# A change to a kernel

A Trainium2 kernel in Tile. Each change is traced through the code before it is run; then its result is given, and at the end why.

## The inputs

From the reference program:

~~~python
D_MODEL = 1024
BATCH = 1
SEQ = 256
DEPTH = 1
N_MIXERS = 4
NORM_EPS = 1e-6
NEG_INF = -1e30
F32 = jnp.float32
MOBA_HEADS = 16
MOBA_HEAD_DIM = D_MODEL // MOBA_HEADS
MOBA_BLOCK = 256
MOBA_TOPK = 3
MOBA_Q_CHUNK = 16
RWKV_HEAD_DIM = 64
RWKV_HEADS = D_MODEL // RWKV_HEAD_DIM
RWKV_DECAY_LORA = 64
RWKV_AAA_LORA = 64
RWKV_GATE_LORA = 160
RWKV_GN_EPS = 64e-5
RWKV_N_MIX = 6
SSD_D_INNER = 2 * D_MODEL
SSD_HEAD_DIM = 64
SSD_HEADS = SSD_D_INNER // SSD_HEAD_DIM
SSD_GROUPS = 4
SSD_STATE = 128
SSD_CONV = 4
SSD_CHUNK = 128
SSD_CONV_DIM = SSD_D_INNER + 2 * SSD_GROUPS * SSD_STATE
SSD_IN_DIM = SSD_D_INNER + SSD_CONV_DIM + SSD_HEADS
SSD_NORM_EPS = 1e-5
CONF_KERNEL = 31
CONF_LN_EPS = 1e-5
D_FF = 2816
FFN_CONV = 3
HEAD_DIM = 64
N_SB_HEADS = 8
N_FOX_HEADS = 8
SB_WIDTH = N_SB_HEADS * HEAD_DIM
FOX_WIDTH = N_FOX_HEADS * HEAD_DIM
MIX_WIDTH = SB_WIDTH + FOX_WIDTH
IN_WIDTH = 3 * SB_WIDTH + 3 * FOX_WIDTH + N_FOX_HEADS
BLOCK_Q = 128
N_MOD = 9
EPS = 1e-6
def setup_inputs(seed=0):
    out = dict(first_inputs(seed))
    for name, value in second_inputs(seed + 1).items():
        if name != "x":
            out[name + "_2"] = value
    return out
def setup_inputs(seed=0):
    import zlib
    import numpy as np
    out = dict(_drawn_inputs(seed))
    spreads = {}
    factors = {'norm_mix': 6.647,
     'norm_ffn': 3.605,
     'ffn_conv_b': 6.878,
     'b_mod_2': 3.667,
     'g_ffn1_2': 6.365,
     'g_mix_2': 4.587,
     'g_q_2': 8.0,
     'g_k_2': 8.0,
     'g_ffn2_2': 7.975}
    for name, (base, spread) in spreads.items():
        noise = np.random.default_rng([zlib.crc32(name.encode()), seed]).standard_normal(out[name].shape)
        drawn = base * np.exp(spread * noise) if base else spread * noise
        out[name] = jnp.asarray(drawn.astype(out[name].dtype))
    for name, factor in factors.items():
        out[name] = (out[name] * factor).astype(out[name].dtype)
    return out
~~~

## The kernel

This version passes the check below. Parts that the changes do not touch are left out, as marked.

~~~python
from contextlib import ExitStack
import numpy as np
import concourse.bass as bass
import concourse.tile as tile
from concourse import mybir
from concourse.masks import make_identity
from concourse._compat import with_exitstack
F32 = mybir.dt.float32
# ... lines 9 to 14 stand in the diff
KT = D // P
NJ = 2816 // P
NPAIR = 8
PC = 1024
# ... lines 19 to 43 stand in the diff
for _n, _w in (("nm", 8), ("nf", 8), ("nfin", 8), ("g1", 8), ("gm", 8), ("g2", 8), ("bmod", 72),
               ("gq", 4), ("gk", 4), ("cw0", 44), ("cw1", 44), ("cw2", 44), ("cb", 44), ("bf", 1)):
    VEC[_n] = (_off, _w)
    _off += _w
NVEC = _off
@with_exitstack
def block_kernel(ctx: ExitStack, tc: tile.TileContext, xT, vec, crep, wstream, wf, wmod, out):
    nc = tc.nc
    act, dve, pool, pe = nc.scalar, nc.vector, nc.gpsimd, nc.tensor
    const = ctx.enter_context(tc.tile_pool(name="const", bufs=1))
    work = ctx.enter_context(tc.tile_pool(name="work", bufs=2))
    wpool = ctx.enter_context(tc.tile_pool(name="wpool", bufs=3))
    psum = ctx.enter_context(tc.tile_pool(name="psum", bufs=4, space=bass.MemoryType.PSUM))
    uid = [0]
    def nm(s):
        uid[0] += 1
# ... lines 60 to 71 stand in the diff
        pe.matmul(o, lhsT, rhs, start=start, stop=stop, skip_group_check=True)
    def mm3(o, sh, sl, mh, ml, start=False, stop=False):
        mm(o, sh, mh, start=start)
# ... lines 75 to 125 stand in the diff
        return const.tile([P, 1536], dt, tag=tag, name=nm(tag), bufs=1)
    vh, vl = [None, None], [None, None]
    def v_alloc():
        for i in range(2):
            for lst, tag in ((vh, "va" if i == 0 else "vb"), (vl, "vc" if i == 0 else "vd")):
                lst[i] = big(tag, F32R).rearrange("p (t a f) -> p t a f", t=2, a=4)
                pool.memset(f32(lst[i][:, :, :, 64:128]), 0.0)
    ident = const.tile([P, P], F32, tag="ident", name="ident")
    make_identity(nc, ident)
    identr = const.tile([P, P], F32R, tag="identr", name="identr")
    dve.tensor_copy(identr, ident)
    ones = const.tile([P, P], F32, tag="ones", name="ones")
# ... lines 138 to 142 left out
    for o in (0, 256):
        pool.affine_select(out=cmask[:, o : o + P], in_=cmask[:, o : o + P], compare_op=ALU.is_ge,
                           fill=BIG, base=0, pattern=[[-1, P]], channel_multiplier=1)
    tmp = wt(384)
    pool.memset(tmp, 0.0)
    for o in (0, 256):
        pool.affine_select(out=tmp[:, o : o + P], in_=tmp[:, o : o + P], compare_op=ALU.is_gt,
                           fill=-BIG, base=0, pattern=[[1, P]], channel_multiplier=-1)
    smask = const.tile([P, 384], F32R, tag="smask", name="smask")
# ... lines 152 to 154 left out
    pool.affine_select(out=tmp2[:, 0:P], in_=tmp2[:, 0:P], compare_op=ALU.is_ge,
                       fill=0.0, base=0, pattern=[[-1, P]], channel_multiplier=1)
    ntri = const.tile([P, 256], F32R, tag="ntri", name="ntri")
    dve.tensor_copy(ntri, tmp2)
    ctri = const.tile([P, 256], F32, tag="ctri", name="ctri")
    pool.memset(ctri, 1.0)
    pool.affine_select(out=ctri[:, 0:P], in_=ctri[:, 0:P], compare_op=ALU.is_ge,
                       fill=0.0, base=0, pattern=[[1, P]], channel_multiplier=-1)
    hsel = const.tile([P, 2], F32, tag="hsel", name="hsel")
    pool.memset(hsel, 1.0)
    pool.affine_select(out=hsel[:, 0:1], in_=hsel[:, 0:1], compare_op=ALU.is_ge,
# ... lines 166 to 184 stand in the diff
    mstate = {"loaded": 0, "done": 0}
    def mod_start():
        cst["c"] = big("vd", F32)[:, 0:D]
        act.dma_start(cst["c"], crep)
        act.activation(cst["c"], cst["c"], AF.Silu)
    def mod_load(to):
        while mstate["loaded"] < min(to, 72):
            i = mstate["loaded"]
            raw[("m", i)] = big(("va", "vb", "vc")[i % 3], F32)[:, 0:D]
            nc.sync.dma_start(raw[("m", i)], wmod[:, i])
            mstate["loaded"] += 1
    def mod_steps(k):
        for _ in range(k):
            i = mstate["done"]
            if i >= 72:
                return
            mod_load(i + 3)
            dve.scalar_tensor_tensor(out=raw[("m", i)], in0=raw[("m", i)], scalar=1.0, in1=cst["c"],
                                     op0=ALU.mult, op1=ALU.mult, accum_out=modacc[:, i : i + 1])
            mstate["done"] += 1
    gm = {}
    def mod_vectors(s, gname):
        o = 24 * s
        dve.tensor_tensor(out=mod[:, o : o + 16], in0=modacc[:, o : o + 16],
                          in1=vcol("bmod", o, 16), op=ALU.add)
        a = const.tile([P, 8], F32, tag=f"ga{s}", name=f"ga{s}")
        dve.scalar_tensor_tensor(out=a, in0=mod[:, o + 8 : o + 16], scalar=1.0, in1=vcol(gname, 0, 8),
                                 op0=ALU.add, op1=ALU.mult)
        gm[s] = (a, mod[:, o : o + 8])
    def mod_gate(s, f):
        o = 24 * s + 16
        dve.tensor_tensor(out=mod[:, o : o + 8], in0=modacc[:, o : o + 8],
                          in1=vcol("bmod", o, 8), op=ALU.add)
        g = const.tile([P, 8], F32, tag=f"gate{s}", name=f"gate{s}")
        dve.tensor_scalar(g, mod[:, o : o + 8], 1.0, f, op0=ALU.add, op1=ALU.mult)
        return g
    def sumsq(b, col, k, scale=1.0):
        sq = wt(T)
        act.activation(sq, x[:, k], AF.Square, scale=scale)
        for i in range(2):
            mm(b[:, col + i : col + i + 1], sq[:, i * P : (i + 1) * P], ones[:, 0:1],
# ... lines 226 to 243 stand in the diff
            dve.scalar_tensor_tensor(out=t, in0=x[:, k], scalar=g[:, k : k + 1], in1=row,
                                     op0=ALU.mult, op1=ALU.mult)
            if shift is None:
                act.copy(hh[:, k], t)
                dve.tensor_tensor(out=hl[:, k], in0=t, in1=f32(hh[:, k]), op=ALU.subtract)
            else:
# ... lines 250 to 267 stand in the diff
            o = acc[m // 2][:, (m % 2) * T : (m % 2) * T + T]
            c = slice(m * P, (m + 1) * P)
            mm3(o, wh[:, c], wl[:, c], ah, al, start=(first and m % 2 == 0), stop=last)
    def two_tiles(b, pa, pb):
        ws = (weights(pa), weights(pb))
        for k in range(KT):
            c = slice(k * P, (k + 1) * P)
# ... lines 275 to 286 stand in the diff
                for s in range(2):
                    act.activation(cc[:, s], b[:, s * T : (s + 1) * T], AF.Identity,
                                   bias=vcol("cb", s * NJ + j), scale=vcol("cw2", s * NJ + j))
                for s in range(2):
                    for tap in (1, 2):
                        dve.scalar_tensor_tensor(
                            out=cc[:, s, tap:], in0=b[:, s * T : (s + 1) * T - tap],
                            scalar=vcol(f"cw{2 - tap}", s * NJ + j), in1=cc[:, s, tap:],
                            op0=ALU.mult, op1=ALU.add)
                act.activation(sg, cc[:, 0], AF.Silu)
                dve.tensor_tensor(out=a, in0=sg, in1=cc[:, 1], op=ALU.mult)
            else:
                act.activation(sg, b[:, 0:T], AF.Silu)
                dve.tensor_tensor(out=a, in0=b[:, T : 2 * T], in1=sg, op=ALU.mult)
            act.copy(ah, a)
            dve.tensor_tensor(out=al, in0=a, in1=f32(ah), op=ALU.subtract)
            per_unit(j)
            if pend is not None:
# ... lines 305 to 312 stand in the diff
            wh, wl = weights((w, "v", 4 * c + i))
            for kk in range(2):
                k = 2 * i + kk
                r = slice(kk * 512, (kk + 1) * 512)
                for t in range(2):
                    o = bs[t]
                    tk = slice(t * P, (t + 1) * P)
                    mm(o, hh[:, k, tk], wh[:, r], start=(k == 0))
                    mm(o, hh[:, k, tk], wl[:, r])
                    mm(o, hl[:, k, tk], wh[:, r], stop=(k == KT - 1))
        for t in range(2):
            src = bs[t].rearrange("p (a s f) -> p a s f", a=4, s=2)
            for s in range(2):
                oh = vh[c][:, t, :, s * 128 : s * 128 + 64]
                ol = vl[c][:, t, :, s * 128 : s * 128 + 64]
                act.copy(oh, src[:, :, s])
                dve.tensor_tensor(out=ol, in0=src[:, :, s], in1=f32(oh), op=ALU.subtract)
    def qk_tiles(w, p):
        b = bank()
# ... lines 332 to 339 stand in the diff
        act.copy(qh[:, 1], b[:, T : 2 * T])
        dve.scalar_tensor_tensor(out=ql[:, 0], in0=b[:, 0:T], scalar=scale, in1=f32(qh[:, 0]),
                                 op0=ALU.mult, op1=ALU.subtract)
        dve.tensor_tensor(out=ql[:, 1], in0=b[:, T : 2 * T], in1=f32(qh[:, 1]), op=ALU.subtract)
        return qh, ql
    def qk_normed(b, fp, gq, gk):
        sq, qk = wt(), wt()
        act.activation(sq, b, AF.Square)
        act.copy(qk, b)
        s = bank()
        for c in range(4):
            mm(s[:, 2 * c : 2 * c + 2], sq[:, c * P : (c + 1) * P], hsel, start=(c == 0), stop=True)
        u = work.tile([P, 8], F32, tag="hu", name=nm("hu"))
        dve.tensor_scalar(u, s[:, 0:8], 1.0 / 64, EPS, op0=ALU.mult, op1=ALU.add)
        r = work.tile([P, 8], F32, tag="hr", name=nm("hr"))
        pool.tensor_tensor(out=r, in0=u, in1=mhalf, op=ALU.pow)
        re = wt().rearrange("p (c f) -> p c f", c=8)
# ... lines 357 to 364 stand in the diff
                                     op0=ALU.mult, op1=ALU.mult)
        qh, ql = qk_tile_pair()
        act.copy(qh.rearrange("p a b -> p (a b)"), qk)
        dve.tensor_tensor(out=ql.rearrange("p a b -> p (a b)"), in0=qk,
                          in1=f32(qh.rearrange("p a b -> p (a b)")), op=ALU.subtract)
# ... lines 370 to 386 stand in the diff
            mm(b[:, P:384], fk, ftr[:, 0:T], stop=True)
        sm = wt(384)
        mn = work.tile([P, 2], F32, tag="mn", name=nm("mn"), bufs=4)
        for t, (o, n) in enumerate(((0, P), (P, T))):
            dve.tensor_tensor_reduce(sm[:, o : o + n], b[:, o : o + n], cmask[:, o : o + n], 1.0, 3.0e38,
                                     ALU.add, ALU.min, mn[:, t : t + 1])
        if fq is not None:
            mz = work.tile([P, 2], F32, tag="mz", name=nm("mz"), bufs=4)
            pool.tensor_tensor(out=mz, in0=mn, in1=fq, op=ALU.subtract)
            mn = work.tile([P, 2], F32, tag="mn2", name=nm("mn2"), bufs=4)
            pool.tensor_tensor(out=mn, in0=mz, in1=fq, op=ALU.add)
        pr = wt(384)
        sums = work.tile([P, 2], F32, tag="sums", name=nm("sums"), bufs=4)
        for t, (o, n) in enumerate(((0, P), (P, T))):
            act.activation(pr[:, o : o + n], sm[:, o : o + n], AF.Exp, bias=mn[:, t : t + 1], scale=-1.0,
                           accum_out=sums[:, t : t + 1])
        rs = work.tile([P, 2], F32, tag="rs", name=nm("rs"), bufs=4)
        dve.reciprocal(rs, sums)
        for t, (o, n) in enumerate(((0, P), (P, T))):
# ... lines 406 to 412 stand in the diff
        return split384(b[:, 0:384])
    def split384(src):
        ph, pl = rt(), rt()
# ... lines 416 to 444 stand in the diff
    def attend(pts, pair):
        c, a = pair // 4, pair % 4
# ... lines 447 to 477 stand in the diff
        act.copy(wfh, wfs)
        dve.tensor_tensor(out=wfl, in0=wfs, in1=f32(wfh), op=ALU.subtract)
        b = bank()
        for k in range(KT):
            mm3(b[0:8, 0:T], wfh[:, k], wfl[:, k], hh[:, k], hl[:, k], start=(k == 0), stop=(k == KT - 1))
        y = work.tile([8, T], F32, tag="fy", name="fy", bufs=1)
        e = work.tile([8, T], F32, tag="fe", name="fe", bufs=1)
        bf = vcol("bf")[0:8]
        act.activation(e, b[0:8, 0:T], AF.Abs, bias=bf)
        dve.tensor_scalar(y, b[0:8, 0:T], bf, 0.0, op0=ALU.add, op1=ALU.min)
        act.activation(e, e, AF.Exp, scale=-1.0)
        act.activation(e, e, AF.Ln, bias=1.0)
# ... lines 490 to 496 left out
        mm(f[:, 0:8], ctri[:, 0:P], lf40[:, 0, 0:8], start=True, stop=True)
        mm(f[:, 8:16], ctri[:, P:T], lf40[:, 0, 0:8])
        mm(f[:, 8:16], ctri[:, 0:P], lf40[:, 1, 0:8], stop=True)
        fq = work.tile([P, 2, 8], F32, tag="fq", name="fq", bufs=1)
        dve.tensor_copy(fq.rearrange("p i h -> p (i h)"), f[:, 0:16])
        g = bank()
        mm(g[0:40, 0:T], lf40[:, 0], ctri, start=True)
        mm(g[0:40, P:T], lf40[:, 1], ctri[:, 0:P], stop=True)
        th = work.tile([40, T], F32R, tag="fth", name="fth", bufs=1)
        act.copy(th, g[0:40, 0:T])
# ... lines 507 to 592 stand in the diff
    return w[:, c0 : c0 + P].reshape(KT, P, P).transpose(1, 0, 2).reshape(P, PC)
def layout(inputs):
    g = {k: np.asarray(v) for k, v in inputs.items()}
    xT = np.ascontiguousarray(g["x"][0].T.reshape(KT, P, T).transpose(1, 0, 2))
    cw = g["ffn_conv_w"][0]
    bf = np.zeros((P, 1), np.float32)
    bf[0:8, 0] = g["b_f_2"][0]
    vec = np.concatenate(
# ... lines 601 to 603 left out
        axis=1)
# ... lines 605 to 615 left out
    def piece(pc):
        w, kind, i = pc
        if w == "a":
            if kind == "v":
                return vpiece(wqkv, 2 * D + 512 * (i // 4), i % 4)
            if kind == "o":
                return wo[i * P : (i + 1) * P]
            return _cols(wqkv, (0 if kind == "q" else D) + i * P)
        if w == "b":
            if kind == "v":
                return vpiece(win, 1024 + 1536 * (i // 4), i % 4)
            h = SB_FOX[i]
            if kind == "o":
                return wo2[h * P : (h + 1) * P]
            base = (0 if kind == "q" else 512) + (h * P if h < 4 else 1536 + (h - 4) * P)
            return _cols(win, base)
        gate, up, down = ff[w]
        if kind == "d":
# ... lines 634 to 644 stand in the diff
def kernel(**inputs):
    import concourse.bacc as _bacc
    import concourse.tile as _tile
    from concourse import mybir as _mybir
    from concourse.bass_utils import run_bass_kernel_spmd as _run
    nc = _bacc.Bacc("TRN2", target_bir_lowering=False, num_devices=1)
    arrays, args = {}, []
    for name, a in layout(inputs).items():
        arrays[f"in_{name}_dram"] = a
        args.append(nc.dram_tensor(f"in_{name}_dram", a.shape, _mybir.dt.from_np(a.dtype), kind="ExternalInput").ap())
    args.append(nc.dram_tensor("out_0_dram", (P, KT, T), _mybir.dt.float32, kind="ExternalOutput").ap())
# ... lines 656 to 660 left out
~~~

## The check

Each version is built for the chip and then run in the instruction-level simulator with its race detector on. The run must end, and the outputs must be finite and agree with the reference within bounds. A version can fail by a data race, a semaphore race, a deadlock, NaN or inf, wrong values, a read of memory that it has not written, or a refusal by the build. The simulator fills memory that was never written with NaN and refuses most reads of bytes that still belong to an earlier tile. Tile gives a tile its slot at its first write; tiles of one tag take their slots in the order in which the code first writes them, while other ready work may be reordered; a deadlock over slots is found when the kernel is built. The race detector takes semaphore waits and drains, with what follows from them, as order. Queue order serves between TensorE's matmuls and transposes, except in the row-tile case below; on another engine it does not order a compute instruction's write after an earlier compute instruction's read, whatever the distance. It also counts as data races, when nothing orders them, two engines on one PSUM bank and 32-partition quadrant, reads included; two matmuls from different row tiles of one tiling mode into one bank and quadrant; and two Pool instructions in which different Q7 cores both read or both write the same 16 partitions, the cores being counted from each operand's start partition. A wait on an engine's compute instruction covers its earlier compute instructions. Most reads of SBUF or PSUM bytes last written under another tensor's name are refused, padding included.

## Change 1, to the kernel above

~~~diff
--- before.py
+++ after.py
@@ -9,6 +9,7 @@
 F32R = mybir.dt.float32r
 AF = mybir.ActivationFunctionType
 ALU = mybir.AluOpType
+AX = mybir.AxisListType
 P = 128
 T = 256
 D = 1024
@@ -19,25 +20,25 @@
 EPS = 1e-6
 BIG = float(2.0**100)
 def _stream():
-    groups = []
+    s = []
     for w in ("a", "b"):
-        groups.append([(w, "q", 0), (w, "k", 0)])
-        groups.append([(w, "v", i) for i in range(2)])
-        groups.append([(w, "v", i) for i in range(2, 4)])
-        for p in range(1, NPAIR):
-            groups.append([(w, "q", p), (w, "k", p)] + ([(w, "o", p - 2)] if p > 1 else []))
-            if p == (3 if w == "a" else 2):
-                groups.append([(w, "v", i) for i in range(4, 6)])
-                groups.append([(w, "v", i) for i in range(6, 8)])
-        groups.append([(w, "o", NPAIR - 2), (w, "o", NPAIR - 1)])
+        qk = [[(w, "q", p), (w, "k", p)] for p in range(NPAIR)]
+        s += qk[0] + qk[1] + [(w, "v", i) for i in range(4)]
+        for p in range(2, NPAIR):
+            s += qk[p]
+            if p == V1_AT[w] + 2:
+                s += [(w, "v", i) for i in range(4, 8)]
+        s += [(w, "o", p) for p in range(NPAIR)]
         for f in ("0", "1") if w == "a" else ("2",):
-            groups.append([(f, "g", 0), (f, "u", 0)])
+            s += [(f, "g", 0), (f, "u", 0)]
             for j in range(1, NJ):
-                groups.append([(f, "g", j), (f, "u", j), (f, "d", j - 1)])
-            groups.append([(f, "d", NJ - 1)])
-    return groups
-GROUPS = _stream()
-NPIECES = sum(len(g) for g in GROUPS)
+                s += [(f, "g", j), (f, "u", j), (f, "d", j - 1)]
+            s.append((f, "d", NJ - 1))
+    return s
+V1_AT = {"a": 2, "b": 0}
+PIECES = _stream()
+NPIECES = len(PIECES)
+PER_LOAD = 2
 SB_FOX = [0, 4, 1, 5, 2, 6, 3, 7]
 VEC = {}
 _off = 0
@@ -60,12 +61,14 @@
         return f"{s}_{uid[0]}"
     def bank():
         return psum.tile([P, 512], F32, tag="rot", name=nm("rot"), bufs=4)
+    def acc_bank(i):
+        return psum.tile([P, 512], F32, tag=f"acc{i}", name=nm("acc"), bufs=1)
     def accs():
-        return [psum.tile([P, 512], F32, tag=f"acc{i}", name=nm("acc"), bufs=1) for i in range(4)]
+        return [acc_bank(i) for i in range(4)]
     def wt(n=512):
-        return work.tile([P, 512], F32, tag="w", name=nm("w"), bufs=10)[:, 0:n]
+        return work.tile([P, 512], F32, tag="w", name=nm("w"), bufs=8)[:, 0:n]
     def rt(n=384):
-        return work.tile([P, 384], F32R, tag="r", name=nm("r"), bufs=14)[:, 0:n]
+        return work.tile([P, 384], F32R, tag="r", name=nm("r"), bufs=12)[:, 0:n]
     def f32(ap):
         return ap.bitcast(F32)
     def mm(o, lhsT, rhs, start=False, stop=False):
@@ -75,51 +78,42 @@
         mm(o, sh, ml)
         mm(o, sl, mh, stop=stop)
     x = const.tile([P, KT, T], F32, tag="x", name="x")
-    act.dma_start(x[:, 0:4], xT[:, 0:4])
-    act.dma_start(x[:, 4:8], xT[:, 4:8])
+    for i in range(4):
+        act.dma_start(x[:, 2 * i : 2 * i + 2], xT[:, 2 * i : 2 * i + 2])
     vecs = const.tile([P, NVEC], F32, tag="vecs", name="vecs")
     act.dma_start(vecs, vec)
     def vcol(name, i=0, n=1):
         o = VEC[name][0] + i
         return vecs[:, o : o + n]
-    pieces = [pc for g in GROUPS for pc in g]
-    group_of, first_of = {}, []
-    n = 0
-    for gi, g in enumerate(GROUPS):
-        first_of.append(n)
-        for pc in g:
-            group_of[pc] = gi
-            n += 1
-    index_of = {pc: i for i, pc in enumerate(pieces)}
+    index_of = {pc: i for i, pc in enumerate(PIECES)}
     raw, hi, lo = {}, {}, {}
-    LOAD_AHEAD, SPLIT_AHEAD = 2, 5
+    LOAD_AHEAD, SPLIT_AHEAD = 6, 4
     state = {"loaded": 0, "split": 0}
-    def load_to(g):
-        while state["loaded"] <= min(g, len(GROUPS) - 1):
-            gi = state["loaded"]
-            k = len(GROUPS[gi])
-            t = wpool.tile([P, 3 * PC], F32, tag="w32", name=nm("w32"), bufs=3)
-            s = first_of[gi] * PC
-            nc.sync.dma_start(t[:, : k * PC], wstream[:, s : s + k * PC])
-            for i, pc in enumerate(GROUPS[gi]):
-                raw[pc] = t[:, i * PC : (i + 1) * PC]
-            state["loaded"] += 1
+    def load_to(i):
+        while state["loaded"] <= min(i, NPIECES - 1):
+            n = state["loaded"]
+            k = min(PER_LOAD, NPIECES - n)
+            t = wpool.tile([P, PER_LOAD * PC], F32, tag="w32", name=nm("w32"), bufs=4)
+            nc.sync.dma_start(t[:, : k * PC], wstream[:, n * PC : (n + k) * PC])
+            for i_ in range(k):
+                raw[PIECES[n + i_]] = t[:, i_ * PC : (i_ + 1) * PC]
+            state["loaded"] += k
     def split_to(i):
         while state["split"] <= min(i, NPIECES - 1):
-            pc = pieces[state["split"]]
-            load_to(group_of[pc])
-            h = wpool.tile([P, PC], F32R, tag="wh", name=nm("wh"), bufs=7)
-            l = wpool.tile([P, PC], F32R, tag="wl", name=nm("wl"), bufs=7)
+            pc = PIECES[state["split"]]
+            load_to(state["split"])
+            h = wpool.tile([P, PC], F32R, tag="wh", name=nm("wh"), bufs=6)
+            l = wpool.tile([P, PC], F32R, tag="wl", name=nm("wl"), bufs=6)
             act.copy(h, raw[pc])
             dve.tensor_tensor(out=l, in0=raw[pc], in1=f32(h), op=ALU.subtract)
             hi[pc], lo[pc] = h, l
             state["split"] += 1
     def weights(pc):
         i = index_of[pc]
-        load_to(group_of[pc] + LOAD_AHEAD)
+        load_to(i + LOAD_AHEAD)
         split_to(i + SPLIT_AHEAD)
         return hi[pc], lo[pc]
-    load_to(1)
+    load_to(3)
     wfs = const.tile([P, KT, 8], F32, tag="wfs", name="wfs")
     act.dma_start(wfs, wf)
     def big(tag, dt):
@@ -166,19 +160,20 @@
                        fill=0.0, base=63, pattern=[[0, 1]], channel_multiplier=-1)
     pool.affine_select(out=hsel[:, 1:2], in_=hsel[:, 1:2], compare_op=ALU.is_ge,
                        fill=0.0, base=-64, pattern=[[0, 1]], channel_multiplier=1)
-    fself = big("va", F32)[:, 0:1024].rearrange("p (h q) -> p h q", h=8)
-    pool.memset(fself, 0.0)
+    fsel = const.tile([P, 8], F32R, tag="fsel", name="fsel")
+    tmp3 = wt(8)
+    pool.memset(tmp3, 0.0)
     for b in (0, -32):
-        pool.affine_select(out=fself, in_=fself, compare_op=ALU.not_equal, fill=1.0, base=b,
-                           pattern=[[-1, 8], [0, P]], channel_multiplier=1)
-    fsel = const.tile([P, 8, P], F32R, tag="fsel", name="fsel")
-    dve.tensor_copy(fsel, fself)
+        pool.affine_select(out=tmp3, in_=tmp3, compare_op=ALU.not_equal, fill=1.0, base=b,
+                           pattern=[[-1, 8]], channel_multiplier=1)
+    dve.tensor_copy(fsel, tmp3)
     ftr = const.tile([P, T], F32R, tag="ftr", name="ftr")
     pool.memset(f32(ftr), 0.0)
     lf40 = const.tile([P, 2, 40], F32, tag="lf40", name="lf40")
     pool.memset(lf40, 0.0)
     hh = const.tile([P, KT, T], F32R, tag="hh", name="hh")
     hl = const.tile([P, KT, T], F32R, tag="hl", name="hl")
+    osto = const.tile([P, 2, NPAIR, T], F32R, tag="osto", name="osto")
     modacc = const.tile([P, 72], F32, tag="modacc", name="modacc")
     mod = const.tile([P, 72], F32, tag="mod", name="mod")
     cst = {}
@@ -226,18 +221,26 @@
                start=(k == 0 and i == 0 and col == 0), stop=(k == KT - 1))
     def spread(rs):
         dg = wt(T).rearrange("p (i q) -> p i q", i=2)
-        for i in range(2):
-            dve.tensor_scalar(dg[:, i], ident, rs[:, i : i + 1], None, op0=ALU.mult)
         r = bank()
         for i in range(2):
-            mm(r[:, i * P : (i + 1) * P], ones, dg[:, i], start=(i == 0), stop=True)
-        return r[:, 0:T]
+            dve.tensor_scalar(dg[:, i], ones, rs[:, i : i + 1], None, op0=ALU.mult)
+            pe.transpose(r[:, i * P : (i + 1) * P], dg[:, i], ident)
+        row = work.tile([P, T], F32, tag="row", name=nm("row"))
+        act.copy(row, r[:, 0:T])
+        return row
     def rstd(s):
         u = work.tile([P, 2], F32, tag="nu", name=nm("nu"))
         dve.tensor_scalar(u, s, 1.0 / D, EPS, op0=ALU.mult, op1=ALU.add)
         r = work.tile([P, 2], F32, tag="nr", name=nm("nr"))
         pool.tensor_tensor(out=r, in0=u, in1=mhalf[:, 0:2], op=ALU.pow)
         return r
+    def raw_tiles(g):
+        for k in range(KT):
+            raw_tile(k, g)
+    def raw_tile(k, g):
+        act.activation(hh[:, k], x[:, k], AF.Copy, scale=g[:, k : k + 1])
+        dve.scalar_tensor_tensor(out=hl[:, k], in0=x[:, k], scalar=g[:, k : k + 1], in1=f32(hh[:, k]),
+                                 op0=ALU.mult, op1=ALU.subtract)
     def apply_norm(row, g, shift):
         for k in range(KT):
             t = wt(T)
@@ -250,18 +253,61 @@
                 act.activation(hh[:, k], t, AF.Identity, bias=shift[:, k : k + 1])
                 dve.scalar_tensor_tensor(out=hl[:, k], in0=t, scalar=shift[:, k : k + 1],
                                          in1=f32(hh[:, k]), op0=ALU.add, op1=ALU.subtract)
-    def norm(g, shift=None):
+    def shift_pair(shift):
+        if shift is None:
+            return None
+        sp = const.tile([P, KT, 2], F32R, tag="shp", name=nm("shp"))
+        act.copy(sp[:, :, 0], shift)
+        dve.tensor_tensor(out=sp[:, :, 1], in0=shift, in1=f32(sp[:, :, 0]), op=ALU.subtract)
+        return sp
+    def shift_product(sp, pa, pb):
+        if sp is None:
+            return None
         b = bank()
-        for k in range(KT):
-            sumsq(b, 0, k)
-        apply_norm(spread(rstd(b[:, 0:2])), g, shift)
-    def add_to_x(acc, m, gate):
-        a = acc[m // 2][:, (m % 2) * T : (m % 2) * T + T]
-        if gate is None:
-            dve.tensor_tensor(out=x[:, m], in0=a, in1=x[:, m], op=ALU.add)
-        else:
-            dve.scalar_tensor_tensor(out=x[:, m], in0=a, scalar=gate[:, m : m + 1], in1=x[:, m],
-                                     op0=ALU.mult, op1=ALU.add)
+        for s, pc in enumerate((pa, pb)):
+            wh, wl = weights(pc)
+            o = b[:, 2 * s : 2 * s + 2]
+            for k in range(KT):
+                c = slice(k * P, (k + 1) * P)
+                mm(o, wh[:, c], sp[:, k], start=(s == 0 and k == 0))
+                mm(o, wl[:, c], sp[:, k], stop=(k == KT - 1))
+        cs = work.tile([P, 2], F32, tag="cs", name=nm("cs"))
+        dve.tensor_reduce(cs, b[:, 0:4].rearrange("p (s c) -> p s c", s=2), axis=AX.X, op=ALU.add)
+        return cs
+    def late_norm(b, row, cs):
+        u = wt()
+        for s in range(2):
+            dve.tensor_tensor(out=u[:, s * T : (s + 1) * T], in0=b[:, s * T : (s + 1) * T], in1=row, op=ALU.mult)
+        if cs is not None:
+            for s in range(2):
+                dve.tensor_scalar(u[:, s * T : (s + 1) * T], u[:, s * T : (s + 1) * T], cs[:, s : s + 1], None,
+                                  op0=ALU.add)
+        return u
+    def begin(g, shift, units, row_fn=None):
+        sp = shift_pair(shift)
+        cs = [shift_product(sp, *u) for u in units]
+        if row_fn is None:
+            b = bank()
+            for k in range(KT):
+                sumsq(b, 0, k)
+            row_fn = lambda: spread(rstd(b[:, 0:2]))
+        bs = [bank(), bank()]
+        two_tiles(bs[0], *units[0])
+        row = row_fn()
+        two_tiles(bs[1], *units[1])
+        apply_norm(row, g, shift)
+        return [late_norm(b, row, c) for b, c in zip(bs, cs)]
+    def add_to_x(acc, gate, then=None):
+        for m in range(KT):
+            a = acc[m // 2][:, (m % 2) * T : (m % 2) * T + T]
+            if gate is None:
+                dve.tensor_tensor(out=x[:, m], in0=a, in1=x[:, m], op=ALU.add)
+            else:
+                dve.scalar_tensor_tensor(out=x[:, m], in0=a, scalar=gate[:, m : m + 1], in1=x[:, m],
+                                         op0=ALU.mult, op1=ALU.add)
+            if m % 2 and then is not None:
+                then(m - 1)
+                then(m)
     def proj_back(acc, pc, ah, al, first, last):
         wh, wl = weights(pc)
         for m in range(KT):
@@ -275,12 +321,16 @@
             for s in range(2):
                 mm3(b[:, s * T : (s + 1) * T], ws[s][0][:, c], ws[s][1][:, c], hh[:, k], hl[:, k],
                     start=(k == 0 and s == 0), stop=(k == KT - 1))
-    def ffn(f, gate_fn, per_unit):
+    def ffn(f, g, shift, per_unit, row_fn=None):
+        us = begin(g, shift, [((f, "g", j), (f, "u", j)) for j in range(2)], row_fn)
         acc = accs()
         pend = None
         for j in range(NJ):
-            b = bank()
-            two_tiles(b, (f, "g", j), (f, "u", j))
+            if j < 2:
+                b = us[j]
+            else:
+                b = bank()
+                two_tiles(b, (f, "g", j), (f, "u", j))
             a, sg, ah, al = wt(T), wt(T), rt(T), rt(T)
             if f == "0":
                 cc = wt().rearrange("p (s t) -> p s t", s=2)
@@ -305,8 +355,7 @@
                 proj_back(acc, (f, "d", j - 1), *pend, first=(j == 1), last=False)
             pend = (ah, al)
         proj_back(acc, (f, "d", NJ - 1), *pend, first=False, last=True)
-        gate = gate_fn()
-        return acc, gate
+        return acc
     def v_chunk(w, c):
         bs = [bank(), bank()]
         for i in range(4):
@@ -332,8 +381,8 @@
         two_tiles(b, (w, "q", p), (w, "k", p))
         return b
     def qk_tile_pair():
-        return (work.tile([P, 2, T], F32R, tag="qkh", name=nm("qkh"), bufs=2),
-                work.tile([P, 2, T], F32R, tag="qkl", name=nm("qkl"), bufs=2))
+        return (work.tile([P, 2, T], F32R, tag="qkh", name=nm("qkh"), bufs=3),
+                work.tile([P, 2, T], F32R, tag="qkl", name=nm("qkl"), bufs=3))
     def qk_plain(b, scale):
         qh, ql = qk_tile_pair()
         act.activation(qh[:, 0], b[:, 0:T], AF.Copy, scale=scale)
@@ -357,8 +406,7 @@
         dve.tensor_copy(re, r.unsqueeze(2).to_broadcast([P, 8, 64]))
         rb = bank()
         for c in range(4):
-            mm(rb[:, c * P : (c + 1) * P], re[:, 2 * c : 2 * c + 2].rearrange("p a b -> p (a b)"), ident,
-               start=(c == 0), stop=True)
+            pe.transpose(rb[:, c * P : (c + 1) * P], re[:, 2 * c : 2 * c + 2].rearrange("p a b -> p (a b)"), ident)
         for i, g in ((0, gq), (1, gk)):
             dve.scalar_tensor_tensor(out=qk[:, i * T : (i + 1) * T], in0=qk[:, i * T : (i + 1) * T],
                                      scalar=g[:, fp : fp + 1], in1=rb[:, i * T : (i + 1) * T],
@@ -370,17 +418,22 @@
         return qh, ql
     def rows(s):
         return slice(64 * s, 64 * s + 64)
-    def softmax_scores(qk, s):
+    att = {"n": 0, "late": False}
+    def att_bank():
+        if att["late"]:
+            return bank()
+        att["n"] += 1
+        return acc_bank(att["n"] % 4)
+    def softmax_scores(qk):
         qh, ql = qk
-        b = bank()
-        r = rows(s)
+        bs = [att_bank(), att_bank()]
         for t, (o, n) in enumerate(((0, P), (P, T))):
             tk = slice(t * P, (t + 1) * P)
-            out_ = b[:, o : o + n]
-            mm(out_, qh[r, 0, tk], qh[r, 1, 0:n], start=(t == 0))
-            mm(out_, qh[r, 0, tk], ql[r, 1, 0:n])
-            mm(out_, ql[r, 0, tk], qh[r, 1, 0:n], stop=True)
-        return b
+            for i, (sq, sk) in enumerate(((qh, qh), (qh, ql), (ql, qh))):
+                for s in range(2):
+                    r = rows(s)
+                    mm(bs[s][:, o : o + n], sq[r, 0, tk], sk[r, 1, 0:n], start=(t == 0 and i == 0), stop=(i == 2))
+        return bs
     def softmax_probs(b, fq=None, fk=None):
         if fk is not None:
             mm(b[:, 0:P], fk, ftr[:, 0:P])
@@ -406,7 +459,7 @@
             dve.tensor_scalar(pr[:, o : o + n], pr[:, o : o + n], rs[:, t : t + 1], None, op0=ALU.mult)
         return pr
     def probs_transposed(pr):
-        b = bank()
+        b = att_bank()
         pe.transpose(b[:, 0:P], pr[:, 0:P], ident)
         pe.transpose(b[:, P : 2 * P], pr[:, P : 2 * P], ident)
         pe.transpose(b[:, 2 * P : 3 * P], pr[:, 2 * P : 3 * P], ident)
@@ -416,29 +469,29 @@
         act.copy(ph, src)
         dve.tensor_tensor(out=pl, in0=src, in1=f32(ph), op=ALU.subtract)
         return ph, pl
-    def stick_weights(qk, s):
+    def stick_scores(qk):
         qh, ql = qk
-        b = bank()
-        r = rows(s)
+        bs = [att_bank(), att_bank()]
         for t, (o, n, q0) in enumerate(((0, T, 0), (T, P, P))):
             tk = slice(t * P, (t + 1) * P)
-            out_ = b[:, o : o + n]
-            mm(out_, qh[r, 1, tk], qh[r, 0, q0:T], start=(t == 0))
-            mm(out_, qh[r, 1, tk], ql[r, 0, q0:T])
-            mm(out_, ql[r, 1, tk], qh[r, 0, q0:T])
-        mm(b[:, 0:384], identr, smask)
-        az = wt(384)
-        act.activation(az, b[:, 0:384], AF.Abs)
-        act.activation(az, az, AF.Exp, scale=-1.0)
-        act.activation(az, az, AF.Ln, bias=1.0)
-        sp = wt(384)
-        dve.scalar_tensor_tensor(out=sp, in0=b[:, 0:384], scalar=0.0, in1=az, op0=ALU.max, op1=ALU.add)
-        sh, sl = rt(), rt()
-        act.copy(sh, sp)
-        dve.tensor_tensor(out=sl, in0=sp, in1=f32(sh), op=ALU.subtract)
-        for v in (sh, sl):
-            mm(b[:, 0:384], ntri[:, 0:P], v)
-            mm(b[:, P : 2 * P], ntri[:, P : 2 * P], v[:, T:384], stop=(v is sl))
+            for i, (sk, sq) in enumerate(((qh, qh), (qh, ql), (ql, qh))):
+                for s in range(2):
+                    r = rows(s)
+                    mm(bs[s][:, o : o + n], sk[r, 1, tk], sq[r, 0, q0:T], start=(t == 0 and i == 0))
+        out_ = []
+        for b in bs:
+            mm(b[:, 0:384], identr, smask)
+            az = wt(384)
+            act.activation(az, b[:, 0:384], AF.Abs)
+            act.activation(az, az, AF.Exp, scale=-1.0)
+            act.activation(az, az, AF.Ln, bias=1.0)
+            dve.scalar_tensor_tensor(out=az, in0=b[:, 0:384], scalar=0.0, in1=az, op0=ALU.max, op1=ALU.add)
+            out_.append((b, split384(az)))
+        return out_
+    def stick_weights(b, v):
+        for u in v:
+            mm(b[:, 0:384], ntri[:, 0:P], u)
+            mm(b[:, P : 2 * P], ntri[:, P : 2 * P], u[:, T:384], stop=(u is v[1]))
         w = wt(384)
         act.activation(w, b[:, 0:384], AF.Exp)
         return split384(w)
@@ -447,31 +500,50 @@
         b = bank()
         for s, (ph, pl) in enumerate(pts):
             cs = slice(64 * s, 64 * s + 128)
-            mm3v(b[:, 0:T], vh[c][:, 0, a, cs], vl[c][:, 0, a, cs], ph[:, 0:T], pl[:, 0:T], start=(s == 0))
-            mm3v(b[:, P:T], vh[c][:, 1, a, cs], vl[c][:, 1, a, cs], ph[:, T:384], pl[:, T:384], stop=(s == 1))
-        oh, ol = rt(T), rt(T)
+            mm3(b[:, 0:T], vh[c][:, 0, a, cs], vl[c][:, 0, a, cs], ph[:, 0:T], pl[:, 0:T], start=(s == 0))
+            mm3(b[:, P:T], vh[c][:, 1, a, cs], vl[c][:, 1, a, cs], ph[:, T:384], pl[:, T:384], stop=(s == 1))
+        oh, ol = osto[:, 0, pair], osto[:, 1, pair]
         act.copy(oh, b[:, 0:T])
         dve.tensor_tensor(out=ol, in0=b[:, 0:T], in1=f32(oh), op=ALU.subtract)
         return oh, ol
-    mm3v = mm3
-    def moba():
-        acc = accs()
+    def attention(w, g, shift, order, qk_fn, score_fn, prob_fn, extra):
+        att["late"] = False
+        us = begin(g, shift, [((w, "q", p), (w, "k", p)) for p in range(2)])
+        qk = {p: qk_fn(p, us[p]) for p in range(2)}
+        v_chunk(w, 0)
+        extra()
         pend = None
-        qk = qk_plain(qk_tiles("a", 0), -0.125)
-        v_chunk("a", 0)
         for p in range(NPAIR):
-            sc = [softmax_scores(qk, s) for s in range(2)]
-            pr = [softmax_probs(b) for b in sc]
-            if p + 1 < NPAIR:
-                qk = qk_plain(qk_tiles("a", p + 1), -0.125)
-            pts = [probs_transposed(t) for t in pr]
+            if p == 6:
+                att["late"] = True
+                acc = accs()
+            sc = score_fn(p, qk.pop(p))
             if pend is not None:
-                proj_back(acc, ("a", "o", p - 1), *pend, first=(p == 1), last=False)
-            if p == 2:
-                v_chunk("a", 1)
-            pend = attend(pts, p)
-        proj_back(acc, ("a", "o", NPAIR - 1), *pend, first=False, last=True)
+                attend(pend, order[p - 1])
+            if p + 2 < NPAIR:
+                b = bank()
+                two_tiles(b, (w, "q", p + 2), (w, "k", p + 2))
+                qk[p + 2] = qk_fn(p + 2, b)
+            else:
+                for i in range(2):
+                    o = 2 * (p - 6) + i
+                    proj_back(acc, (w, "o", o), osto[:, 0, order[o]], osto[:, 1, order[o]], first=(o == 0), last=False)
+            if p == V1_AT[w]:
+                v_chunk(w, 1)
+            pend = prob_fn(p, sc)
+        for o in (4, 5):
+            proj_back(acc, (w, "o", o), osto[:, 0, order[o]], osto[:, 1, order[o]], first=False, last=False)
+        attend(pend, order[7])
+        for o in (6, 7):
+            proj_back(acc, (w, "o", o), osto[:, 0, order[o]], osto[:, 1, order[o]], first=False, last=(o == 7))
         return acc
+    def moba(g):
+        return attention(
+            "a", g, None, list(range(NPAIR)),
+            lambda p, b: qk_plain(b, -0.125),
+            lambda p, qk: [softmax_probs(b) for b in softmax_scores(qk)],
+            lambda p, pr: [probs_transposed(t) for t in pr],
+            lambda: None)
     def forget_prefix():
         wfh = work.tile([P, KT, 8], F32R, tag="wfh", name="wfh", bufs=1)
         wfl = work.tile([P, KT, 8], F32R, tag="wfl", name="wfl", bufs=1)
@@ -507,86 +579,75 @@
         act.copy(ftr[0:8], g[0:8, 0:T])
         dve.tensor_tensor(out=ftr[32:40], in0=g[32:40, 0:T], in1=f32(th[32:40]), op=ALU.subtract)
         return fq
-    def mixer():
-        acc = accs()
+    def mixer(g, shift):
         gq = const.tile([P, 4], F32, tag="gqs", name="gqs")
         dve.tensor_scalar(gq, vcol("gq", 0, 4), -0.125, None, op0=ALU.mult)
         gk = vcol("gk", 0, 4)
-        def qk_of(p):
-            b = qk_tiles("b", p)
+        fq = []
+        def qk_fn(p, b):
             h = SB_FOX[p]
             return qk_plain(b, 0.125) if h < 4 else qk_normed(b, h - 4, gq, gk)
-        pend = None
-        qk = qk_of(0)
-        v_chunk("b", 0)
-        fq = forget_prefix()
-        for p in range(NPAIR):
+        def score_fn(p, qk):
             h = SB_FOX[p]
-            if h >= 4:
-                sc = [softmax_scores(qk, s) for s in range(2)]
-                pr = [softmax_probs(sc[s], fq[:, :, 2 * (h - 4) + s], fsel[:, 2 * (h - 4) + s]) for s in range(2)]
-            else:
-                pts = [stick_weights(qk, s) for s in range(2)]
-            if p + 1 < NPAIR:
-                qk = qk_of(p + 1)
-            if h >= 4:
-                pts = [probs_transposed(t) for t in pr]
-            if pend is not None:
-                proj_back(acc, ("b", "o", p - 1), *pend, first=(p == 1), last=False)
-            if p == 1:
-                v_chunk("b", 1)
-            pend = attend(pts, h)
-        proj_back(acc, ("b", "o", NPAIR - 1), *pend, first=False, last=True)
-        return acc
-    norm(vcol("nm", 0, 8))
+            if h < 4:
+                return stick_scores(qk)
+            bs = softmax_scores(qk)
+            hs = [2 * (h - 4) + s for s in range(2)]
+            return [softmax_probs(bs[s], fq[0][:, :, hs[s]], fsel[:, hs[s] : hs[s] + 1].to_broadcast([P, P]))
+                    for s in range(2)]
+        def prob_fn(p, sc):
+            if SB_FOX[p] < 4:
+                return [stick_weights(*t) for t in sc]
+            return [probs_transposed(t) for t in sc]
+        return attention("b", g, shift, SB_FOX, qk_fn, score_fn, prob_fn, lambda: fq.append(forget_prefix()))
+    raw_tiles(vcol("nm", 0, 8))
     v_alloc()
-    acc = moba()
-    for m in range(KT):
-        add_to_x(acc, m, None)
-    norm(vcol("nf", 0, 8))
+    acc = moba(vcol("nm", 0, 8))
+    add_to_x(acc, None, lambda m: raw_tile(m, vcol("nf", 0, 8)))
     mod_start()
+    def steps(j0, j1, total):
+        n = j1 - j0 + 1
+        return lambda j: mod_steps((j - j0 + 1) * total // n - (j - j0) * total // n) if j0 <= j <= j1 else None
+    acc = ffn("0", vcol("nf", 0, 8), None, steps(2, 18, 16))
+    mod_vectors(0, "g1")
     gfg = const.tile([P, 8], F32, tag="gfg", name="gfg")
-    acc, _ = ffn("0", lambda: None, lambda j: mod_steps(1 if j < 16 else 2))
-    mod_vectors(0, "g1")
     dve.tensor_tensor(out=gfg, in0=gm[0][0], in1=vcol("nfin", 0, 8), op=ALU.mult)
-    for m in range(KT):
-        add_to_x(acc, m, None)
-    b = bank()
+    add_to_x(acc, None, lambda m: raw_tile(m, gfg))
+    rows12 = []
+    def joint_rows():
+        b = rows12[0]
+        r1 = rstd(b[:, 0:2])
+        u2 = work.tile([P, 2], F32, tag="u2", name="u2", bufs=1)
+        dve.tensor_tensor(out=u2, in0=r1, in1=r1, op=ALU.mult)
+        dve.tensor_tensor(out=u2, in0=b[:, 2:4], in1=u2, op=ALU.mult)
+        r2 = rstd(u2)
+        r12 = work.tile([P, 2], F32, tag="r12", name="r12", bufs=1)
+        dve.tensor_tensor(out=r12, in0=r2, in1=r1, op=ALU.mult)
+        rows12.append(spread(r1))
+        return spread(r12)
+    rows12.append(bank())
     for k in range(KT):
-        sumsq(b, 0, k)
-        sumsq(b, 2, k, scale=vcol("nfin", k))
-    r1 = rstd(b[:, 0:2])
-    u2 = work.tile([P, 2], F32, tag="u2", name="u2", bufs=1)
-    s2 = work.tile([P, 2], F32, tag="s2", name="s2", bufs=1)
-    dve.tensor_copy(s2, b[:, 2:4])
-    dve.tensor_tensor(out=u2, in0=r1, in1=r1, op=ALU.mult)
-    dve.tensor_tensor(out=u2, in0=u2, in1=s2, op=ALU.mult)
-    r2 = rstd(u2)
-    r12 = work.tile([P, 2], F32, tag="r12", name="r12", bufs=1)
-    dve.tensor_tensor(out=r12, in0=r2, in1=r1, op=ALU.mult)
-    row1 = spread(r1)
-    row12 = spread(r12)
-    apply_norm(row12, gfg, gm[0][1])
-    for k in range(KT):
-        dve.scalar_tensor_tensor(out=x[:, k], in0=x[:, k], scalar=vcol("nfin", k), in1=row1,
-                                 op0=ALU.mult, op1=ALU.mult)
-    acc, gate = ffn("1", lambda: mod_gate(0, 0.5), lambda j: mod_steps(2 if j % 2 else 3))
+        sumsq(rows12[0], 0, k)
+        sumsq(rows12[0], 2, k, scale=vcol("nfin", k))
+    def finish_first_block(j):
+        if j == 1:
+            for k in range(KT):
+                dve.scalar_tensor_tensor(out=x[:, k], in0=x[:, k], scalar=vcol("nfin", k), in1=rows12[1],
+                                         op0=ALU.mult, op1=ALU.mult)
+        steps(2, 21, 48)(j)
+    acc = ffn("1", gfg, gm[0][1], finish_first_block, joint_rows)
+    gate = mod_gate(0, 0.5)
     mod_vectors(1, "gm")
-    for m in range(KT):
-        add_to_x(acc, m, gate)
-    norm(*gm[1])
+    add_to_x(acc, gate, lambda m: raw_tile(m, gm[1][0]))
     v_alloc()
-    acc = mixer()
+    acc = mixer(*gm[1])
     gate = mod_gate(1, 1.0)
     mod_vectors(2, "g2")
-    for m in range(KT):
-        add_to_x(acc, m, gate)
-    norm(*gm[2])
-    acc, gate = ffn("2", lambda: mod_gate(2, 0.5), lambda j: None)
-    for m in range(KT):
-        add_to_x(acc, m, gate)
-        if m % 2:
-            nc.sync.dma_start(out[:, m - 1 : m + 1], x[:, m - 1 : m + 1])
+    add_to_x(acc, gate, lambda m: raw_tile(m, gm[2][0]))
+    mod_start()
+    acc = ffn("2", *gm[2], steps(3, 18, 8))
+    gate = mod_gate(2, 0.5)
+    add_to_x(acc, gate, lambda m: nc.sync.dma_start(out[:, m - 1 : m + 1], x[:, m - 1 : m + 1]) if m % 2 else None)
 def _feat(v):
     return np.ascontiguousarray(v.reshape(-1, P).T)
 def _cols(w, c0):
@@ -634,11 +695,8 @@
             return down[i * P : (i + 1) * P]
         return _cols(gate if kind == "g" else up, i * P)
     ws = np.empty((P, NPIECES * PC), np.float32)
-    n = 0
-    for grp in GROUPS:
-        for pc in grp:
-            ws[:, n * PC : (n + 1) * PC] = piece(pc)
-            n += 1
+    for n, pc in enumerate(PIECES):
+        ws[:, n * PC : (n + 1) * PC] = piece(pc)
     wf = np.ascontiguousarray(win[:, 3072:3080].reshape(KT, P, 8).transpose(1, 0, 2))
     wmod = np.ascontiguousarray(g["w_mod_2"][0].T.reshape(72, P, D).transpose(1, 0, 2))
     return {"xT": xT, "vec": np.ascontiguousarray(vec), "crep": crep, "wstream": ws, "wf": wf, "wmod": wmod}
~~~

### Trace

1. Hunks in order.
- `AX` is added for the reduce.
- `_stream` becomes a flat list `PIECES`, loaded two pieces per tile.
- `acc_bank(i)` is split out. Tag "w" goes from 10 to 8 buffers, "r" from 14 to 12.
- `x` loads in four DMAs. "w32" becomes 4 tiles of 2 pieces, and "wh"/"wl" go from 7 to 6.
- `fsel` shrinks to [P, 8]. `osto` [P, 2, 8, 256] is new.
- `spread` and `qk_normed` use `pe.transpose`. `raw_tile`, `shift_pair`, `shift_product`, `late_norm` and `begin` are new.
- `add_to_x` loops inside. `ffn` starts with `begin`. "qkh"/"qkl" go to 3.
- Scores of both heads interleave over two banks, taken from the acc tags until pair 6.
- `attention` replaces the bodies of `moba` and `mixer`.
- The main sequence gets new counts of modulation steps and a second `mod_start()`.
- The host packing follows `PIECES`.

2. Space. Per partition, growth is osto 16 KiB, qkh/qkl 4 KiB and "row" 2 KiB. Savings are w32 4, wh/wl 8, w 4, r 3 and fsel about 4 KiB. The net is slightly smaller, apart from small tiles, so no space refusal follows.

3. Stream order. For "a" the list is q0 k0 q1 k1 v0..v3, q2 k2, q3 k3, q4 k4, v4..v7, and so on, then o0..o7. `attention` consumes units 0 and 1, then v_chunk 0. At p it takes q/k of p+2, and at `p == V1_AT[w]` v_chunk 1. With `V1_AT["a"]` = 2, v4 follows q4/k4 on both sides; for "b" it follows q2/k2. The orders agree, and `layout` packs by the same list.

4. Split ring under `shift_product`. Does unit 1 overrun six slots? `weights(k1)` at relative index 3 calls `split_to(7)`, so pieces 6 and 7 need the slots of pieces 0 and 1, which `two_tiles(bs[0], ...)` still reads later in the code. That reader needs only raw `hh`, `hl`, pieces 0 and 1 and a bank. None of these depends on pieces 6 or 7, and other ready work may be reordered ahead, so the ring advances.

5. PSUM "rot". In the joint case the first writes are rows12[0], two shift products (freed by the reduce), bs[0], the spread of r1, the spread of r12, bs[1]. At most four are live. In mixer at p = 6 the stick scores hold two and `attend` takes one, which fits.

6. Row tiles. `mm(bs[s][:, o : o + n], sq[r, 0, tk], ...)` puts rows 0–63 in bs[0] and rows 64–127 in bs[1], so different row tiles go to different banks. `start` falls on the first matmul of each bank only. The acc tags rotate 1, 2, 3, 0. Mixer p = 0 holds acc1/acc2 only to `stick_weights`, before p = 1 transposes ask for them. `accs()` gets its first writes at p = 6, after the earlier readers.

7. Operands. `sp` is written in both columns before `mm(o, wh[:, c], sp[:, k], ...)`. `tmp3` is fully memset. `dg` with ones times rs, transposed, gives rs along the free dimension. `late_norm` reads one PSUM operand. In `joint_rows`, u2 is SBUF and b is PSUM, again one PSUM tensor. For `AF.Copy` with a pointer scale, the Trainium skill's ScalarE page allows scale as a per-partition pointer. These arithmetic forms agree with normalising after the product.

8. `osto`. At p the call `attend(pend, order[p - 1])` writes pair p-1. The o products 0..3 at p = 6, 7 read finished pairs, and `attend(pend, order[7])` stands before o6 and o7. "r" holds pend 4 plus stick scores 4, then 4 more after `attend`, within 12.

9. Modulation counts. `steps(2, 18, 16)` telescopes to 16, so indices 0..15 are done after ffn "0", which `mod_vectors(0)` needs. `steps(2, 21, 48)` telescopes to 48, indices 16..63. Readers: gate 0 takes 16..23, vectors 1 take 24..39, gate 1 takes 40..47, vectors 2 take 48..63. The sums are all there. The remaining 8 run in ffn "2" through `steps(3, 18, 8)`. In the code before the change, 28 + 44 or more steps finished all 72 before mixer.

10. Does that leave tiles open across mixer? `mod_steps` runs `mod_load(i + 3)`, and `mod_load` continues `while mstate["loaded"] < min(to, 72)`. At i = 15 it loads to 18; ffn "1" picks those up with no v tile between. At i = 63, `to` is 66, so indices 64 and 65 are loaded: 64 % 3 = 1 gives tag "vb", 65 % 3 = 2 gives "vc". Both are `big(...)` with `bufs=1`, first written by `nc.sync.dma_start(raw[("m", i)], wmod[:, i])` in ffn "1".

11. Who reads them last? The next `mod_steps` call is in ffn "2" at j = 3 or later: `dve.scalar_tensor_tensor(out=raw[("m", i)], in0=raw[("m", i)], ... in1=cst["c"], ...)` for i = 64, then 65. Between them stands `v_alloc()` for mixer, which takes new tiles in "va", "vc", "vb", "vd"; `pool.memset(f32(lst[i][:, :, :, 64:128]), 0.0)` is their first write. The new "vb" tile (vh[1]) can get the one slot only when raw m64 is released, after its reader.

12. Can that reader be pulled forward by reordering? Its in1 is `cst["c"]` from the second `mod_start()`, a new tile in "vd", written by `act.dma_start(cst["c"], crep)`. The "vd" tile before it is mixer's vl[1], and tag order puts its memset first. vl[1] is released only after `attend` with c = 1 reads `vl[c]` together with `vh[c]`, that is, vh[1] in "vb". So: vh[1] waits for m64's release, m64's reader waits for the new c in "vd", c waits for vl[1]'s release, vl[1]'s readers wait for vh[1]. The cycle closes. Tag "vc" has the same shape: vl[0] waits for m65, whose reader needs c. No schedule breaks it, because each edge is a data or slot dependency.

13. Remaining places: `finish_first_block` at j = 1 reads rows12[1] after `joint_rows` appended it, and "row" has two slots. The final output DMA covers x two tiles at a time after both are updated, since `then(m - 1)` returns None for even indices.

14. Weighing. The only fault found is the slot cycle over "vb"/"vc"/"vd", caused by the two prefetched modulation tiles left unread before mixer. It holds on every order and is met at build, ahead of any value or race. The forecast is a deadlock over slots.

Verdict before the run: it deadlocks (chance of passing: 4 in 100).

### Result

The version deadlocked.

~~~text
DeadlockException: Deadlock detected!
Tile vb_1022_6701 (needed by I-6702, InstMemset from kernel.py::126) is waiting for a slot of tag 'vb' of pool 'const' (bufs=1); all of that tag's slots are held by vb_1013_6603.
Tile vd_1349_8543 (needed by I-8544, InstDMACopy from kernel.py::183) is waiting for a slot of tag 'vd' of pool 'const' (bufs=1); all of that tag's slots are held by vd_1023_6703.
Tile vc_1021_6699 (needed by I-6700, InstMemset from kernel.py::126) is waiting for a slot of tag 'vc' of pool 'const' (bufs=1); all of that tag's slots are held by vc_1014_6606.
Tile va_1441_9133 (needed by I-9134, InstDMACopy from kernel.py::189) is waiting for a slot of tag 'va' of pool 'const' (bufs=1); all of that tag's slots are held by va_1020_6697.
Tile wh_1175_7564 (needed by I-7566, InstTensorCopy from kernel.py::107) is waiting for a slot of tag 'wh' of pool 'wpool' (bufs=6); all of that tag's slots are held by wh_1111_7252, wh_1113_7268, wh_1116_7286, wh_1118_7302, wh_1145_7414, wh_1147_7418.
Tile rot_1142_7396 (needed by I-7397, InstMatmult from kernel.py::75) is waiting for a slot of tag 'rot' of pool 'psum' (bufs=4); all of that tag's slots are held by rot_1076_7017, rot_1077_7018, rot_1108_7248, rot_1109_7249.
Tile w32_1266_8012 (needed by I-8013, InstDMACopy from kernel.py::97) is waiting for a slot of tag 'w32' of pool 'wpool' (bufs=4); all of that tag's slots are held by w32_1144_7412, w32_1174_7562, w32_1205_7712, w32_1235_7862.
If the tiles on a line above must be live at the same time, raise bufs= for their tag or give some of them another tag.
  line 714, in kernel: with _tile.TileContext(nc) as tc:
~~~

## Trying a fix

Steps 10 to 12 found it. The holders vb_1013_6603 and vc_1014_6606 are modulation tiles 64 and 65; the waiting vb_1022 and vc_1021 are mixer's `vh[1]` and `vl[0]`. The waiting vd_1349 is the second `c`, held off by vd_1023, `vl[1]`. The prefetch must stop at 64.

~~~diff
--- before.py
+++ after.py
@@ -194,5 +194,5 @@
             if i >= 72:
                 return
-            mod_load(i + 3)
+            mod_load(min(i + 3, 64) if i < 64 else i + 3)
             dve.scalar_tensor_tensor(out=raw[("m", i)], in0=raw[("m", i)], scalar=1.0, in1=cst["c"],
                                      op0=ALU.mult, op1=ALU.mult, accum_out=modacc[:, i : i + 1])
~~~

Steps 16 to 63 finish in ffn "1" with nothing loaded beyond 63, so mixer's four v tiles get their slots. Tiles 64 to 66 are first requested in ffn "2", after the second `c`. No buffer is added, and every index is still loaded before its use. The waits on wh, rot and w32 look like consequences of the v tiles. The remaining risk is a race or wrong value that the build stop hid. Chance of passing: 84 in 100.

The patched version passed the check.

The run confirms that with nothing loaded beyond index 63 before mixer, the build ends and the check passes; the patched version was not run on a chip. The patch cures the fault: it takes the two early loads out of the tags that `v_alloc()` needs. It gives up only the prefetch of tiles 64 and 65 across mixer. At i = 15 no v tile comes between load and use, so that place needs no cap.

## Why change 1 failed

The message shows tiles waiting for slots that other tiles hold. A tile waits until a slot of its tag is released, and a slot is released only after the last use of the tile in it. The last reader of a prefetched tile must therefore not depend, directly or through the slots of other tags, on a later tile that waits for that same slot. Before the change, 28 + 44 steps finished all 72 before mixer, so no prefetched tile was left.

On a chip. The build stops while the instructions are being ordered, so no program exists and nothing reaches a chip.

The trace in hindsight. Steps 9 to 12 decided it, and they hold.

The first result settles the slot cycle. The patched version settles, for the simulator, the doubts over row tiles, the split ring, PSUM banks and operands in steps 4 to 8.

To carry over. When a change spreads a prefetching loop over two phases, check how far the prefetch runs past the last step of the first phase, whether other tiles need the slots it fills before its readers come, and whether those readers depend on these tiles, even through other tags.
